# A change to a kernel

A Trainium2 kernel in raw Bass. Each change is traced through the code before it is run; then its result is given, and at the end why.

## The inputs

From the reference program:

~~~python
D_MODEL = 1024
BATCH = 1
SEQ = 256
DEPTH = 2
CTX_LEN = 256
GRID_W = 64
HEAD_DIM = 64
BRANCH_WIDTH = 512
N_BRANCH = 3
CONV_WIDTH = BRANCH_WIDTH
CONV_K = 3
NA_HEADS = BRANCH_WIDTH // HEAD_DIM
NA_WIDTH = NA_HEADS * HEAD_DIM
NA_ROWS_MAX = 8
NA_COLS = 16
NA_QCOL_BLOCK = 16
NA_KCOL_BLOCK = 32
SW_Q_HEADS = BRANCH_WIDTH // HEAD_DIM
SW_KV_HEADS = 2
SW_Q_WIDTH = SW_Q_HEADS * HEAD_DIM
SW_KV_WIDTH = SW_KV_HEADS * HEAD_DIM
SW_WINDOW = 128
SW_BLOCK = 128
ROPE_BASE = 10000.0
ROPE_AXIS_FREQS = HEAD_DIM // 4
N_EXPERTS = 16
EXPERT_FF = 1024
CAPACITY_FACTOR = 2
RMS_EPS = 1e-6
NEG = -1e30
IN_SPLITS = [CONV_WIDTH] * 3 + [NA_WIDTH] * 3 + [SW_Q_WIDTH, SW_KV_WIDTH, SW_KV_WIDTH] + [D_MODEL] * N_BRANCH
IN_WIDTH = 3 * CONV_WIDTH + 3 * NA_WIDTH + SW_Q_WIDTH + 2 * SW_KV_WIDTH + N_BRANCH * D_MODEL
kernel_name = 'hybrid_dit_conv_natten_swa_ec_moe'
_drawn_inputs = setup_inputs
def setup_inputs(seed: int = 0) -> dict:
    key = jax.random.key(seed)
    ks = jax.random.split(key, 19)
    D = D_MODEL
    def nrm(k, shape, scale):
        return jax.random.normal(k, shape, jnp.float32) * scale
    return {
        'x': nrm(ks[0], (BATCH, SEQ, D), 1.0),
        'c': nrm(ks[1], (BATCH, D), 1.0),
        'ctx': nrm(ks[2], (BATCH, CTX_LEN, D), 1.0),
        'c_ctx': nrm(ks[3], (D,), 1.0),
        'w_ada': nrm(ks[4], (DEPTH, D, 6 * D), 0.5 * D ** -0.5),
        'b_ada': nrm(ks[5], (DEPTH, 6 * D), 0.02),
        'g_mix': 1.0 + nrm(ks[6], (DEPTH, D), 0.02),
        'w_in': nrm(ks[7], (DEPTH, D, IN_WIDTH), D ** -0.5),
        'conv_w': nrm(ks[8], (DEPTH, CONV_K, CONV_WIDTH), CONV_K ** -0.5),
        'na_rpb': nrm(ks[9], (DEPTH, NA_HEADS, 2 * NA_ROWS_MAX - 1, 2 * NA_COLS - 1), 0.1),
        'sw_sink': nrm(ks[10], (DEPTH, SW_Q_HEADS), 0.5),
        'w_branch': nrm(ks[11], (DEPTH, N_BRANCH, BRANCH_WIDTH, D), BRANCH_WIDTH ** -0.5),
        'w_out': nrm(ks[12], (DEPTH, D, D), D ** -0.5),
        'g_ffn': 1.0 + nrm(ks[13], (DEPTH, D), 0.02),
        'w_router': nrm(ks[14], (DEPTH, D, N_EXPERTS), D ** -0.5),
        'w_exp_gate': nrm(ks[15], (DEPTH, N_EXPERTS, D, EXPERT_FF), D ** -0.5),
        'w_exp_up': nrm(ks[16], (DEPTH, N_EXPERTS, D, EXPERT_FF), D ** -0.5),
        'w_exp_down': nrm(ks[17], (DEPTH, N_EXPERTS, EXPERT_FF, D), EXPERT_FF ** -0.5),
        'g_final': 1.0 + nrm(ks[18], (D,), 0.02),
    }
def setup_inputs(seed=0):
    import zlib
    import numpy as np
    out = dict(_drawn_inputs(seed))
    spreads = {}
    factors = {'g_mix': 4.159, 'na_rpb': 45.019, 'sw_sink': 8.0, 'g_ffn': 5.275, 'g_final': 8.302}
    for name, (base, spread) in spreads.items():
        noise = np.random.default_rng([zlib.crc32(name.encode()), seed]).standard_normal(out[name].shape)
        drawn = base * np.exp(spread * noise) if base else spread * noise
        out[name] = __import__('jax').numpy.asarray(drawn.astype(out[name].dtype))
    for name, factor in factors.items():
        out[name] = (out[name] * factor).astype(out[name].dtype)
    return out
~~~

## The kernel

This version passes the check below. Parts that the changes do not touch are left out, as marked.

~~~python
from contextlib import ExitStack
import numpy as np
import concourse.bass as bass
from concourse import mybir
D = 1024
SEQ = 256
CTX = 256
TOK = SEQ + CTX
DEPTH = 2
GRID_W = 64
HD = 64
BW = 512
NE = 16
# ... lines 14 to 17 left out
NTT = TOK // 128
# ... lines 19 to 22 left out
SLOT = 4096
# ... lines 24 to 34 left out
NBLK = 3
# ... lines 36 to 83 left out
        self.bank = bank
        self.before = before
# ... lines 86 to 102 left out
        self.half = half
# ... lines 104 to 121 left out
        self.ns = ns
# ... lines 123 to 158 left out
class Plan:
# ... lines 160 to 174 left out
        self.sums = 0
# ... lines 176 to 185 left out
    def tile(self, act=False, dve=False, bank=None, counted=True):
# ... lines 187 to 189 left out
        if own:
            bank = self.turn % NBLK
# ... lines 192 to 213 left out
        before = [free] if free else [c for a, b, c in self.occupants if a < hi and lo < b]
# ... lines 215 to 235 left out
def make_plan():
# ... lines 237 to 292 left out
    def ada(l, c, loaded=None, buffer=0):
        def go():
            halves = loaded or [P.load([(0, (4, 512), ("w_ada", l, 512 * c, 512, 4 * r, 4))]) for r in range(2)]
            v, half = c // 2, c % 2
            mm = P.tile(dve=True)
# ... lines 298 to 309 left out
    def window_ada(l, c, pieces):
        mm = P.tile(act=True)
# ... lines 312 to 318 left out
    for l in range(DEPTH):
        P.layer = l
        last = l == DEPTH - 1
# ... lines 322 to 532 left out
        for p in range(KB):
# ... lines 534 to 537 left out
            sums = dpair(0, p)
# ... lines 539 to 541 left out
        for p in range(KB):
            nxt, atoms = qk("sw", p + 1) if p + 1 < KB else (None, [])
            sums = dpair(1, p)
            if last:
                mid = len(sums) // 2
                now = ((4,), (5, 6), (7,), (8,))[p]
                sums = sums[:mid] + [("call", ada(l, now[0]))] + sums[mid:] + [("call", ada(l, c)) for c in now[1:]]
# ... lines 549 to 604 left out
        ns = 1 if last else 2
# ... lines 606 to 720 left out
def hybrid_dit_kernel(nc, A, out):
# ... lines 722 to 728 left out
    with ctx:
# ... lines 730 to 740 left out
        R_X = region(16384)
        R_RING = region(NRING * 16384)
        R_HT = R_RING + 6 * 16384
        R_WS = region(8192 * NWS)
        R_MRG = region(16384)
        R_PT = region(12288)
        R_P = region(4096)
        R_BIAS = region(2048)
        R_GT = region(2048)
        R_QT = region(2048)
        R_VSW = region(2048)
        X = sb("X", [128, NTT, D], R_X)
# ... lines 753 to 780 left out
        FT = [sb(f"FT{i}", [128, TOK], R_P + 2048 * i) for i in range(2)]
# ... lines 782 to 788 left out
        XN = sb("XN", [128, NTT, D], R_MRG)
# ... lines 790 to 792 left out
        SQA = sb("SQA", [128, 512], R_BIAS)
# ... lines 794 to 811 left out
        STB = [sb(f"STB{i}", [128, SEQ], R_GT + 1024 * i) for i in range(2)]
        YE = sb("YE", [128, 512], R_WS + 18432)
        GF = sb("GF", [128, D], R_RING + 4 * SLOT)
        CONST = sb("CONST", [128, sum(CONST_W)], region(4 * sum(CONST_W)))
        at = [sum(CONST_W[:i]) for i in range(len(CONST_W) + 1)]
        IDENT = CONST[:, at[0]:at[1]]
# ... lines 818 to 835 left out
        SM = sb("SM", [128, 176], region(704))
        SS, VV, SD, RS, NW = (SM[:, 4 * i:4 * i + 4] for i in range(5))
# ... lines 838 to 848 left out
        SSP = SM[:, 112:128].rearrange("p (t i) -> p t i", i=4)
# ... lines 850 to 854 left out
        BANK = [ctx.enter_context(nc.psum_tensor(f"bank{i}", [128, 512], f32)) for i in range(8)]
        BLK, SB_, TB, PVB = BANK, BANK[3:5], BANK[5:7], BANK[7]
        GAB, UAB, XGB, HTB, YAB, SCB = BANK[0], BANK[1], BANK[2:4], BANK[4], BANK[5], BANK[6:8]
        LGB, LATE = BANK[7], BANK[4:7]
        def sem(name):
            return ctx.enter_context(nc.semaphore(name))
# ... lines 861 to 928 left out
        sc_ready = sem("sc_ready")
        x_added = sem("x_added")
        gf_in = sem("gf_in")
        gained = sem("gained")
        out_scaled = [sem(f"out_scaled{t}") for t in range(2)]
        dve_chain = sem("dve_chain")
        act_chain = sem("act_chain")
        zeroed = sem("zeroed")
        sem_named = {"dve_evicted": dve_evicted, "qk_ready": qk_ready, "mrg_ready": mrg_ready, "ht_ready": ht_ready, "pv_ready": pv_ready}
        w_in = [sem(f"w_in{j}") for j in range(NWIN)]
        expert_in = [sem(f"expert_in{j}") for j in range(max(NSL))]
# ... lines 940 to 945 stand in the diff
        def slot_pieces(l, i):
            j = ORDER[l][i]
            if j < NRING:
                return [ring[:, SLOT * j:SLOT * j + SLOT].rearrange("p (k n) -> p k n", k=4)]
            if j == NRING + 2:
                return [turned_rows[:], CONST[:, at[1]:at[1] + D].rearrange("p (k n) -> p k n", k=1)]
# ... lines 952 to 956 left out
            return ORDER[l][c % NSL[l]] == NRING + 1 and c + NSL[l] < NCH - 2
        def expert_row(l, c, k):
            pieces = slot_pieces(l, c % NSL[l])
            piece, r = [(piece, r) for piece in pieces for r in range(piece.shape[1])][k]
            return piece[:, r, :]
# ... lines 962 to 967 stand in the diff
        def released(t):
            return (dve_evicted, t.dve) if t.dve else (act_evicted, t.act)
        def source(ref):
            name, i, c0, n = ref[:4]
            a = A[name]
            if name == "w_branch":
                a = a.rearrange("l b k n -> (l b) k n")
            rows = slice(128 * ref[4], 128 * (ref[4] + ref[5])) if len(ref) > 4 else slice(None)
# ... lines 976 to 990 left out
        def x_tile(d, ntt):
            return X[:, 0:ntt, 128 * d:128 * d + 128]
        def bcast_rows(row):
            return bass.AP(tensor=row.tensor, offset=row.offset, ap=[[0, 128]] + list(row.ap))
        NCONST, NLATE = 10, DEPTH + 2
        block = ctx.enter_context(nc.Block())
        @block.sync
        def _(sp):
            sp.dma_start(IDENT, A["consts"][:, 0:128]).then_inc(const_in, 16)
            def load_expert(l, c, halves=None):
# ... lines 1001 to 1008 left out
                for i, to in enumerate(pieces):
# ... lines 1010 to 1013 left out
            for l in range(DEPTH + 1):
                for s in P.steps[l]:
                    if s.kind == "load":
# ... lines 1017 to 1020 left out
                        if s.chunk is P.chunks[1]:
                            sp.dma_start(X[:, 0:2, :], A["x"].rearrange("o (t p) d -> p (o t) d", p=128)).then_inc(x_in, 16)
                            sp.dma_start(X[:, 2:4, :], A["ctx"].rearrange("o (t p) d -> p (o t) d", p=128)).then_inc(ctx_in, 16)
                        if s.chunk is P.chunks[9]:
                            sp.dma_start(CONST[:, 128:], A["consts"][:, 128:]).then_inc(late_const_in, 16)
                            for l_ in range(DEPTH):
# ... lines 1027 to 1029 left out
                    elif s.kind == "gt2_bias":
                        sp.wait_ge(pv_ready, s.sets)
                        G = 2 * (s.l + 1)
                        rows, cols = 128 // G, D // G
# ... lines 1034 to 1051 left out
                    elif s.kind == "final":
                        sp.wait_ge(chunk_used, last_in_slot(DEPTH - 1, ORDER[DEPTH - 1].index(1)))
                        sp.dma_start(GF[:], bcast_rows(A["g_final"])).then_inc(gf_in, 16)
                        sp.wait_ge(out_scaled[0], 1)
                        sp.dma_start(out[0, 0:128, :], XN[:, 0, :]).then_inc(out_written, 16)
                        sp.wait_ge(out_written, 32)
        @block.gpsimd
        def _(pool):
# ... lines 1060 to 1068 left out
            pool.wait_ge(rpb_in, 16 * DEPTH)
# ... lines 1070 to 1075 left out
            pool.wait_ge(rpb_saved, 16 * DEPTH)
            for l in range(DEPTH):
                for s in P.steps[l]:
                    if s.kind == "bias":
# ... lines 1080 to 1082 left out
                        if l > waited_layer:
                            waited_layer = l
                            pool.wait_ge(x_added, ADD0[l])
# ... lines 1086 to 1126 left out
        def _(act):
            chain = [0]
            norms = [0]
            def link(ins):
                chain[0] += 1
                ins.then_inc(act_chain, 1)
                act.wait_ge(act_chain, chain[0])
            def norm(s):
                nc.scalar.activation(PRIME[:, 15 + norms[0]:16 + norms[0]], IDENT[:, 0:1], ACT.Sqrt)
                for i in range(s.ntt):
                    tt = i
                    if s.layer == DEPTH:
                        act.wait_ge(x_added, ADD0[DEPTH])
                    elif s.layer > 0:
                        tt = 2 * (i % 2) + i // 2
                        act.wait_ge(x_added, ADD0[s.layer] - ADDS[s.layer - 1] + 2 * (i + 1))
# ... lines 1143 to 1166 left out
            for l in range(DEPTH + 1):
                for s in P.steps[l]:
# ... lines 1169 to 1173 left out
                    elif kind == "split":
# ... lines 1175 to 1178 left out
                        elif s.layer and b.buffer == NWS - 1 and b.out == "ac" and b.i == NWS - 1:
                            act.wait_ge(x_added, ADD0[s.layer])
# ... lines 1181 to 1186 left out
                    elif kind == "presquare":
# ... lines 1188 to 1190 left out
                        for tt in range(s.ntt):
                            if s.d == 0:
                                part, junk = X[:, tt, 0:512], SQA[:]
                            else:
                                part, junk = X[:, tt, 512:768], SQA[:, 0:256]
# ... lines 1196 to 1200 left out
                    elif kind == "xt":
                        act.wait_ge(blk_ready, s.tile.ready)
                        nc.scalar.copy(XT[l][:, s.d, 0:SEQ * s.ns], BLK[s.tile.bank][:, 0:SEQ * s.ns]).then_inc(act_evicted, 1)
# ... lines 1204 to 1213 left out
                    elif kind == "done":
# ... lines 1215 to 1220 left out
                        elif b.out == "v":
                            if l == 0 and b.i == 1:
                                act.wait_ge(rpb_tiled, DEPTH)
# ... lines 1224 to 1280 left out
                    elif kind == "route":
# ... lines 1282 to 1286 left out
                        nc.scalar.activation(PRIME[:, 10 + l:11 + l], IDENT[:, 0:1], ACT.Exp)
                        act.wait_ge(dve_evicted, s.lt.dve)
                        nc.scalar.activation(AFF[:, :, 0:s.ns, :], AFF[:, :, 0:s.ns, :], ACT.Exp).then_inc(aff_exp, 1)
                        def late_bank(i):
                            a = s.early[i]
                            act.wait_ge(blk_ready, a.tile.ready)
                            nc.scalar.copy(MBW[l][i % 2][:], BLK[a.tile.bank][:]).then_inc(act_evicted, 1)
                        late_bank(0)
                        act.wait_ge(rs_ready, norms[0])
                        for tt in range(s.ns, s.ntt):
                            last = nc.scalar.activation(XN[:, tt, :], X[:, tt, :], ACT.Copy, scale=RS[:, tt:tt + 1])
# ... lines 1298 to 1302 left out
                    elif kind == "moe":
                        G = 2 if s.ns == 2 else 4
                        tw, nw = 128 // G, D // G
                        def keep(n):
                            for b in range(s.ns):
                                act.wait_ge(gathered, XG0[l] + s.ns * n + b + 1)
                                nc.scalar.copy(XG[b][:], XGB[b][:]).then_inc(xg_ready, 1)
                        keep(0)
                        for e in range(NE):
# ... lines 1312 to 1319 left out
                            hidt = HIDT[l][e % 2][:, :, 0:tw].rearrange("p (h c) t -> p c h t" if G == 2 else "p (c h) t -> p c h t", h=G)
                            nc.scalar.activation(hidt, HTB[:, 0:8 * tw].rearrange("p (c h t) -> p c h t", h=G, t=tw), ACT.Copy,
                                                 scale=0.5).then_inc(hidt_ready, 1)
                            act.wait_ge(gates_turned, e0 + 1)
                            nc.scalar.copy(STB[e % 2][:], HTB[:, 0:SEQ]).then_inc(stb_ready, 1)
# ... lines 1325 to 1336 stand in the diff
                        act.wait_ge(rs_ready, norms[0])
                        nc.scalar.activation(XN[:, 1, :], XN[:, 1, :], ACT.Copy, scale=RS[:, 1:2]).then_inc(out_scaled[1], 1)
                        act.wait_ge(out_scaled[1], 1)
                        act.dma_start(out[0, 128:256, :], XN[:, 1, :]).then_inc(out_written, 16)
        @block.vector
        def _(dve):
            chain = [0]
            counts = dict(norm=0, route=0)
            def link(ins):
                chain[0] += 1
                ins.then_inc(dve_chain, 1)
                dve.wait_ge(dve_chain, chain[0])
# ... lines 1349 to 1352 left out
            def root(ntt):
                n = counts["norm"]
                nc.vector.tensor_scalar(VV[:, 0:ntt], SS[:, 0:ntt], 1.0 / D, EPS, ALU.mult, ALU.add).then_inc(var_ready, 1)
                dve.wait_ge(var_ready, n)
                dve.wait_ge(std_ready, n)
                link(nc.vector.reciprocal(RS[:, 0:ntt], SD[:, 0:ntt]))
                link(nc.vector.tensor_tensor(NW[:, 0:ntt], RS[:, 0:ntt], RS[:, 0:ntt], ALU.mult))
                link(nc.vector.tensor_tensor(NW[:, 0:ntt], NW[:, 0:ntt], VV[:, 0:ntt], ALU.mult))
                link(nc.vector.tensor_scalar(NW[:, 0:ntt], NW[:, 0:ntt], -0.5, 1.5, ALU.mult, ALU.add))
                nc.vector.tensor_tensor(RS[:, 0:ntt], RS[:, 0:ntt], NW[:, 0:ntt], ALU.mult).then_inc(rs_ready, 1)
                dve.wait_ge(rs_ready, n)
            def finish_modulation(s, turned, sums, reduced, natural=False):
                reduced(nc.vector.tensor_reduce(sums, turned, AX.X, ALU.add))
                m = MOD[:, s.l, s.v, 4 * s.half:4 * s.half + 4, :]
                c0, g0 = 48 * s.l + 8 * s.v + 4 * s.half, 96 + 8 * s.l + 4 * s.half
                bias, gain = COLS[:, c0:c0 + 4], COLS[:, g0:g0 + 4]
                ffn = COLS[:, C_FFN:NCOLS].rearrange("p (k r) -> p r k", r=NROW3)
                if natural:
                    m, gain = SCN[:, 4 * s.half:4 * s.half + 4, :], COLS[:, g0 + 16:g0 + 20]
                elif s.v in (SH2, SC2):
                    bias, gain = ffn[:, 4 * s.l + 2 * (s.v - SH2) + s.half, :], ffn[:, 8 + 2 * s.l + s.half, :]
                bias, gain = (v.unsqueeze(2).broadcast_to((128, 4, 2)) for v in (bias, gain))
                add = nc.vector.tensor_tensor(m, sums, bias, ALU.add)
                if s.v in (SH1, SH2):
                    add.then_inc(mod_ready, 1)
                elif s.v == GT1:
                    link(add)
                    nc.vector.tensor_scalar(m, m, 0.5, None, ALU.mult).then_inc(mod_ready, 1)
                else:
                    link(add)
                    link(nc.vector.tensor_scalar(m, m, 1.0, None, ALU.add))
                    nc.vector.tensor_tensor(m, m, gain, ALU.mult).then_inc(mod_ready, 1)
            def by_column(bank):
                return bank[:].rearrange("p (k j c) -> p k c j", k=4, j=4)[:, :, 0:2, :]
            for l in range(DEPTH + 1):
                for s in P.steps[l]:
                    kind = s.kind
                    if kind == "pre":
                        link(nc.vector.memset(CS[:], 0.0))
                        dve.wait_ge(act_evicted, s.tile.act)
                        link(nc.vector.scalar_tensor_tensor(T2, TC, 1.0, COLS[:, C_COND:C_CONV], ALU.add, ALU.mult))
                        nc.vector.tensor_scalar(CS[:, :, 0:2].rearrange("p k s -> p s k"), T2.rearrange("p (s k) -> p s k", s=2),
                                                0.5, None, ALU.mult).then_inc(cs_ready, 1)
# ... lines 1396 to 1401 left out
                    elif kind == "ada":
                        dve.wait_ge(blk_ready, s.tile.ready)
                        nc.vector.tensor_copy(MB[s.buffer][:], BLK[s.tile.bank][:]).then_inc(dve_evicted, 1)
                    elif kind == "ada2":
                        if s.v == GT2V:
# ... lines 1407 to 1409 left out
                            nc.vector.tensor_tensor(g2, BLK[s.out[0].bank][64 * s.half:64 * s.half + 64, :], g2, ALU.add).then_inc(dve_evicted, 1)
# ... lines 1411 to 1423 left out
                    elif kind == "trmod":
                        dve.wait_ge(act_evicted, s.tile.act)
                        link(nc.vector.tensor_copy(HH[:, s.k, :], FT[s.k % 2][:]))
                        nc.vector.tensor_tensor(HL[:, s.k, :], FT[s.k % 2][:], HH[:, s.k, :].bitcast(f32), ALU.subtract).then_inc(ht_ready, 1)
                    elif kind == "done":
# ... lines 1429 to 1433 left out
                        if b.out == "ax":
# ... lines 1435 to 1438 left out
                            nc.vector.tensor_tensor(U[:, b.i, 0:ns, 1:SEQ + 1], t[:, 0:b.n].rearrange("p (s t) -> p s t", s=ns),
                                                    AC[:, b.i, 0:b.n].rearrange("p (s t) -> p s t", s=ns), ALU.mult).then_inc(dve_evicted, 1)
                        elif b.out == "ab":
# ... lines 1442 to 1450 left out
                            nc.vector.tensor_tensor(ct, ct, t[:, 0:b.n].rearrange("p (s t) -> p s t", s=ns), ALU.mult).then_inc(dve_evicted, 1)
# ... lines 1452 to 1456 left out
                        elif b.out == "nq":
                            dve.wait_ge(act_evicted, b.tile.act)
                            nc.vector.scalar_tensor_tensor(QS[b.p % 2][:, 1, 0:b.n], t[:, 0:b.n], HD ** -0.5,
                                                           QS[b.p % 2][:, 0, 0:b.n].bitcast(f32), ALU.mult, ALU.subtract).then_inc(dve_evicted, 1)
# ... lines 1461 to 1463 left out
                        elif b.out == "br":
                            dve.wait_ge(act_evicted, b.gate.tile.act)
                            g, m = GT[:, 0:b.n], MRG[l][:, b.d, 0:b.n]
                            if b.i == 0:
                                nc.vector.scalar_tensor_tensor(m, g, 1.0, t[:, 0:b.n], ALU.add, ALU.mult).then_inc(dve_evicted, 1)
                            else:
                                nc.vector.scalar_tensor_tensor(g, g, 1.0, t[:, 0:b.n], ALU.add, ALU.mult).then_inc(dve_evicted, 1)
# ... lines 1471 to 1476 left out
                    elif kind == "finish":
                        b = s.blk
                        ns = b.n // SEQ
                        if b.out == "v":
                            dve.wait_ge(blk_ready, b.out_tile.ready)
                            dst = V[:, :, 128 * b.i:128 * b.i + 128] if b.i < KB else VS[:]
                            nc.vector.tensor_copy(dst, BLK[b.out_tile.bank][:].rearrange("p (t c) -> p t c", t=NTT)).then_inc(dve_evicted, 1)
# ... lines 1484 to 1491 left out
                        elif b.out == "out":
                            dve.wait_ge(blk_ready, b.out_tile.ready)
                            xs = x_tile(b.d, 2 * ns)
                            nc.vector.tensor_tensor(xs, xs, BLK[b.out_tile.bank][:, 0:b.n].rearrange("p (t c) -> p t c", t=2 * ns), ALU.add).then_inc(dve_evicted, 1)
# ... lines 1496 to 1511 left out
                    elif kind == "router_bias":
                        dve.wait_ge(blk_ready, s.tile.ready)
                        nc.vector.tensor_reduce(SUMJ[:], IDENT.rearrange("p (j r) -> p r j", j=4), AX.X, ALU.add).then_inc(summer_ready, 1)
                        nc.vector.tensor_copy(BR, BLK[s.tile.bank][:, 0:2 * NE].rearrange("p (q e) -> p q e", q=2)).then_inc(dve_evicted, 1)
                    elif kind == "score":
                        for x in s.pair:
# ... lines 1518 to 1523 left out
                            if x.qt < 2:
# ... lines 1525 to 1532 left out
                                nc.vector.tensor_reduce(NM[u2], MX[u2], AX.X, ALU.max, negate=True).then_inc(max_ready, 1)
                            elif x.br == "na":
                                if x.u >= 2:
                                    dve.wait_ge(turn_ready, x.u - 1)
                                nc.vector.tensor_reduce(NM[u2], sc[:, 0:CTX], AX.X, ALU.max, negate=True).then_inc(max_ready, 1)
                            else:
# ... lines 1539 to 1541 left out
                                nc.vector.tensor_scalar(NM[u2], MX[u2][:, 0:1], sink, -1.0, ALU.max, ALU.mult).then_inc(max_ready, 1)
                    elif kind == "normalise":
# ... lines 1544 to 1556 left out
                        nc.vector.tensor_scalar(PB[u2][:, 0:n], PB[u2][:, 0:n], RSM[u2], None, ALU.mult).then_inc(norm_ready, 1)
                    elif kind == "o_low":
# ... lines 1559 to 1561 left out
                        cols = slice(SEQ * st.grp, SEQ * st.grp + SEQ)
                        nc.vector.tensor_tensor(OL[l][ob][:, st.p, cols], PVB[:, 0:SEQ], OH[l][ob][:, st.p, cols].bitcast(f32), ALU.subtract).then_inc(o_ready, 1)
                    elif kind == "route":
# ... lines 1565 to 1568 left out
                        link(nc.vector.tensor_reduce(SS[:, 0:ntt], SSP[:, 0:ntt, :], AX.X, ALU.add))
# ... lines 1570 to 1572 left out
                        link(nc.vector.tensor_tensor(lt, BLK[s.lt.bank][:, 0:NE * ntt].rearrange("p (t e) -> p t e", e=NE),
                                                     RS[:, 0:ntt].unsqueeze(2).broadcast_to((128, ntt, NE)), ALU.mult))
                        lq = lt.rearrange("p (q j) e -> p q j e", j=2)
                        link(nc.vector.tensor_tensor(lq, lq, BR[:, 0:ns, :].unsqueeze(2).broadcast_to((128, ns, 2, NE)), ALU.add))
                        link(nc.vector.tensor_reduce(RMX[:, 0:ntt], lt, AX.X, ALU.max, negate=True))
# ... lines 1578 to 1583 left out
                        link(nc.vector.tensor_reduce(rs, aff, AX.X, ALU.add))
                        link(nc.vector.reciprocal(RSUM[:, 0:ntt], RSUM[:, 0:ntt]))
                        nc.vector.tensor_tensor(aff, aff, rs.unsqueeze(3).broadcast_to((128, 2, ns, NE)), ALU.mult).then_inc(aff_ready, 1)
                        R = NE * ns
                        dve.wait_ge(blk_ready, s.at.ready)
                        nc.vector.tensor_copy(WK[0:R, :], BLK[s.at.bank][0:R, 0:SEQ]).then_inc(dve_evicted, 1)
# ... lines 1590 to 1595 left out
                        nc.vector.tensor_tensor(CODE[0:R, :], CUM[0:R, :], MASK[0:R, :], ALU.mult).then_inc(code_ready, 1)
                        dve.wait_ge(blk_ready, s.code.ready)
                        nc.vector.tensor_copy(CODT[l][:, :, 0:ns, :].rearrange("p j s e -> p j (s e)"),
                                              BLK[s.code.bank][:, 0:64].rearrange("p (j r) -> p j r", j=2)[:, :, 0:R]).then_inc(dve_evicted, 1)
# ... lines 1600 to 1605 left out
                        for i, a in enumerate(s.early):
                            dve.wait_ge(late_turned, a.turned)
                            if a.v == GT2V:
                                if i == 0:
                                    dve.wait_ge(gt2_in, 32 + 64)
                                for c in range(2):
                                    rows = slice(64 * a.half + 32 * c, 64 * a.half + 32 * c + 32)
# ... lines 1613 to 1615 left out
                    elif kind == "moe":
                        G = 2 if s.ns == 2 else 4
                        tw, nw = 128 // G, D // G
                        adds, add0, xe0 = ADDS[l], ADD0[l], 2 * NPAIR * l
                        def scale(n):
                            for h in range(2):
# ... lines 1622 to 1624 left out
                                if s.ns == 2:
                                    got = XGB[h][:].rearrange("p (a e t) -> p a e t", a=8, e=2)
                                else:
                                    got = XGB[0][:].rearrange("p (a h e t) -> p h a e t", a=4, h=2, e=2)[:, h]
                                nc.vector.tensor_tensor(rows, got, sc.unsqueeze(2).unsqueeze(3).broadcast_to((128, 4 * s.ns, 2, CAP)), ALU.mult).then_inc(xe_scaled, 1)
# ... lines 1630 to 1636 stand in the diff
                            else:
                                parts = [(0, c) for c in range(4)]
                            for i, (tile, c) in enumerate(parts):
                                dve.wait_ge(sc_ready, a0 + i + 1)
                                if s.ns == 2:
                                    xs, ys = X[:, tile, 512 * c:512 * c + 512], banks[i][:]
                                else:
                                    xs, ys = X[:, 0:2, 256 * c:256 * c + 256], banks[i][:].rearrange("p (j n) -> p j n", j=2)
                                nc.vector.tensor_tensor(xs, xs, ys, ALU.add).then_inc(x_added, 1)
# ... lines 1646 to 1651 left out
                        def weigh(e):
# ... lines 1653 to 1655 left out
                            for j in range(2):
                                for q in range(s.ns):
                                    last = nc.vector.tensor_scalar(sg[:, j, :, q, :], SLOTS.unsqueeze(1).broadcast_to((128, G, CAP)), CODT[l][:, j, q, e:e + 1],
                                                                   AFF[:, j, q, e:e + 1], ALU.is_equal, ALU.mult)
# ... lines 1660 to 1663 left out
                        for e in range(NE):
# ... lines 1665 to 1668 left out
                            nc.vector.scalar_tensor_tensor(TH[l][:, 0:nw], TH[l][:, 0:nw], 1.0, GAB[:, 0:nw], ALU.add, ALU.mult).then_inc(silu_ready, 1)
# ... lines 1670 to 1674 left out
                            nc.vector.tensor_tensor(HID[l][:, 0:nw], TH[l][:, 0:nw], UAB[:, 0:nw], ALU.mult).then_inc(hid_ready, 1)
                            if e % 2 == 0 and n < NPAIR:
                                scale(n)
                                if n + 2 < NPAIR:
                                    pick(n + 2)
                        add_rows(NE - 2)
# ... lines 1681 to 1693 stand in the diff
            def open_tile(t):
                if t.before is not None:
                    sem_, v = released(t.before)
                    pe.wait_ge(sem_, v)
                return BLK[t.bank]
            def modulation(s, halves=(0, 1)):
                t = open_tile(s.tile) if 0 in halves else BLK[s.tile.bank]
                for kk in halves:
# ... lines 1702 to 1704 left out
                    for j in range(4):
                        last = mm(t[32 * j:32 * j + 32, :], CS[:, 4 * kk + j, :], w[:, j, :], start=kk == 0, stop=kk == 1,
                                  tile_position=(0, 32 * j))
# ... lines 1708 to 1710 left out
            for l in range(DEPTH):
                first_block = True
                for s in P.steps[l]:
                    kind = s.kind
                    if kind == "pre":
                        pe.wait_ge(const_in, 16 * NCONST)
                        t = open_tile(s.tile)
                        nc.tensor.transpose(t[:, 0:NROW1], ROWS[0:NROW1, 0, :], IDENT[0:NROW1, 0:NROW1])
                        nc.tensor.transpose(t[:, NROW1:C_FFN], ROWS[0:NROW2, 1, :], IDENT[0:NROW2, 0:NROW2])
                        for k in range(4):
                            last = nc.tensor.transpose(t[:, C_FFN + NROW3 * k:C_FFN + NROW3 * k + NROW3], ROWS3[:, k::4], IDENT[0:NROW3, 0:NROW3])
# ... lines 1722 to 1725 left out
                    elif kind == "xt":
                        pe.wait_ge(dve_evicted, s.blk.out_tile.dve)
                        t = open_tile(s.tile)
                        for tt in range(2 * s.ns):
                            last = nc.tensor.transpose(t[:, 128 * tt:128 * tt + 128], x_tile(s.d, 2 * s.ns)[:, tt, :], IDENT)
                        last.then_inc(blk_ready, 1)
                        xt_act = s.tile.act
                    elif kind == "logits":
# ... lines 1734 to 1737 left out
                        for j in range(4):
                            last = mm(LGB[32 * j:32 * j + 32, 0:n], WS2[:, 4 * s.d + j, :, :].rearrange("p q e -> p (q e)"), XT[l][:, 4 * s.d + j, 0:n],
                                      start=s.d == 0, stop=s.d == 1, tile_position=(0, 32 * j))
                        if s.d == 1:
                            last.then_inc(logits_ready, 1)
                    elif kind == "router_bias":
                        t = open_tile(s.tile)
                        for k in range(KD):
                            last = mm(t[:, 0:2 * NE], SLOTS[:, 0:1].broadcast_to((128, 128)), SHW[:, k, :, :].rearrange("p q e -> p (q e)"),
                                      start=k == 0, stop=k == KD - 1)
                        last.then_inc(blk_ready, 1)
                    elif kind == "ada2":
                        pe.wait_ge(dve_evicted, s.tile.dve)
                        if s.v == GT2V:
                            t = open_tile(s.out[0])
                            mm(t[:], SELB[:, 1, :], MB[s.buffer][:], start=True, stop=True).then_inc(blk_ready, 1)
                        else:
                            t = open_tile(s.out[0])
                            for k in range(4):
                                cols = slice(k, 512, 4) if s.v in (SH2, SC2) else slice(128 * k, 128 * k + 128)
# ... lines 1758 to 1794 left out
                    elif kind == "finish":
# ... lines 1796 to 1802 left out
                        elif b.out in ("sk", "sq"):
# ... lines 1804 to 1807 left out
                            mm(t[:, 0:SEQ], ROT, QT[:, 0:SEQ], start=True, stop=True).then_inc(rot_ready, 1)
                    elif kind == "score":
# ... lines 1810 to 1814 left out
                        for i, (qp, kp) in enumerate(((0, 0), (0, 1), (1, 0))):
                            for x in s.pair:
                                rows = slice(64 * x.hh, 64 * x.hh + 64)
                                k = KS[x.p % 2][rows, kp, k0:TOK] if x.br == "na" else dup[rows, kp, x.p // 2, k0:TOK]
                                last = mm(SB_[x.u % 2][:, 0:x.nk], QS[x.p % 2][rows, qp, q0:q0 + 128], k, start=i == 0, stop=i == 2,
                                          tile_position=(64 * x.hh, 0))
# ... lines 1821 to 1830 left out
                    elif kind == "pv":
# ... lines 1832 to 1836 left out
                        for c in range(n):
                            for hh in range(2):
# ... lines 1839 to 1841 left out
                                last = mm(PVB[64 * hh:64 * hh + 64, 0:SEQ], v, buf[:, hh, c, :], start=c == 0, stop=c == n - 1,
                                          tile_position=(0, 64 * hh))
                        last.then_inc(pv_ready, 1)
                    elif kind == "route":
# ... lines 1846 to 1874 left out
                        for j in range(2):
                            last = nc.tensor.transpose(t[:, 32 * j:32 * j + R], CODE[0:R, 128 * j:128 * j + 128], IDENT[0:R, 0:R])
                        last.then_inc(blk_ready, 1)
                    elif kind == "moe":
                        G = 2 if s.ns == 2 else 4
                        tw, nw = 128 // G, D // G
                        adds, add0, xg0, xe0 = ADDS[l], ADD0[l], XG0[l], 2 * NPAIR * l
                        xep = XEP[s.ns - 1]
                        def gather(n):
# ... lines 1884 to 1890 left out
                            if s.ns == 2:
                                parts = [[(XGB[h][64 * q:64 * q + 64, :], q, 2 * q, h, 64 * q) for q in range(2)] for h in range(2)]
                            else:
                                parts = [[(XGB[0][64 * h:64 * h + 64, :], 0, 0, h, 64 * h) for h in range(2)]]
                            for side in parts:
                                for j in range(2):
                                    for bank, q, tt, h, at_ in side:
                                        last = mm(bank, SELP[n % 2][:, j, q, :, :].rearrange("p e t -> p (e t)"), XN[:, tt + j, 512 * h:512 * h + 512],
                                                  start=j == 0, stop=j == 1, tile_position=(0, at_))
                                last.then_inc(gathered, 1)
                        def turn_rows(n):
                            for b in range(s.ns):
                                pe.wait_ge(xg_ready, xg0 + s.ns * n + b + 1)
                                for k in range(4):
                                    last = nc.tensor.transpose(XGB[b][:, 128 * k:128 * k + 128], XG[b][:, k::4], IDENT)
                                last.then_inc(xt_turned, 1)
                        def product(out_bank, stationary, c0, spread, rows=None, between=None):
                            for k in range(KD):
# ... lines 1909 to 1918 left out
                                for g in range(G):
                                    last = mm(out_bank[tw * g:tw * g + tw, 0:nw], stationary(k), w[:, g::G] if spread else w[:, nw * g:nw * g + nw],
                                              start=k == 0, stop=k == KD - 1, tile_position=(0, tw * g))
                                if k % 4 == 3:
                                    last.then_inc(chunk_used, 1)
                                elif k % 4 == 1 and by_halves(l, c):
                                    last.then_inc(half_used, 1)
                                if between:
                                    between(k)
                        def scatter(e, first, n):
                            e0, a0, banks = NE * l + e, add0 + adds * e, scatter_banks(e, s.ns)
# ... lines 1930 to 1935 stand in the diff
                                if s.ns == 2:
                                    j, q, c = i // 4, i // 2 % 2, i % 2
                                    rows = slice(64 * c + 32 * q, 64 * c + 32 * q + 32)
                                    last = mm(banks[i][:], STB[e % 2][rows, 128 * j:128 * j + 128], YE[rows, :], start=True, stop=True,
                                              tile_position=(64 * c + 32 * q, 0))
                                else:
                                    rows = slice(32 * i, 32 * i + 32)
                                    for j in range(2):
                                        last = mm(banks[i][:, 256 * j:256 * j + 256], STB[e % 2][rows, 128 * j:128 * j + 128], YE[rows, 0:256],
                                                  start=True, stop=True, tile_position=(32 * i, 0))
                                last.then_inc(sc_ready, 1)
# ... lines 1947 to 1956 left out
                        def turn_hidden(e):
# ... lines 1958 to 1961 left out
                            if 1 < e < NE - 1:
                                pe.wait_ge(x_added, add0 + adds * (e - 1))
                            for c in range(8 // G):
                                cols = slice(c, 512, 4) if G == 2 else slice(128 * c, 128 * c + 128)
                                last = nc.tensor.transpose(HTB[:, 128 * c:128 * c + 128], HID[l][:, cols], IDENT)
                            last.then_inc(hid_turned, 1)
                        def turn_gates(e):
# ... lines 1969 to 1971 left out
                            for j in range(2):
                                last = nc.tensor.transpose(HTB[:, 128 * j:128 * j + 128], SELG[l][:, j, :], IDENT)
                            last.then_inc(gates_turned, 1)
                        def down(e, between=None):
                            if NE * l + e:
                                pe.wait_ge(ye_ready, NE * l + e)
                            if 0 < e < NE - 1:
                                pe.wait_ge(x_added, add0 + adds * e)
# ... lines 1980 to 1982 left out
                        gather(0)
                        turn_rows(0)
                        for e in range(NE):
                            n = e // 2 + 1
                            product(GAB, chosen(e), GATE_AT[e], G == 4, e // 2 if e % 2 == 0 else None, scatter_between(e - 2) if e > 1 else None)
# ... lines 1988 to 1993 stand in the diff
                                down(e - 1, lambda k: turn_hidden(e) if k == 3 else None)
                            else:
                                turn_hidden(e)
                            turn_gates(e)
                        scatter(NE - 2, 0, 4)
                        down(NE - 1, scatter_between(NE - 2))
                        scatter(NE - 1, 0, adds)
# ... lines 2001 to 2020 left out
~~~

## The check

Each version is built for the chip and then run in the instruction-level simulator with its race detector on. The run must end, and the outputs must be finite and agree with the reference within bounds. A version can fail by a data race, a semaphore race, a deadlock, NaN or inf, wrong values, a read of memory that it has not written, or a refusal by the build. The simulator fills memory that was never written with NaN and refuses most reads of bytes that still belong to an earlier tile.

## Change 1, to the kernel above

~~~diff
--- before.py
+++ after.py
@@ -940,6 +940,7 @@
         tail_in = [sem(f"tail_in{j}") for j in range(8)]
         chunk_used = sem("chunk_used")
         half_used = sem("half_used")
+        first_quarters = sem("first_quarters")
         NS = [2] * (DEPTH - 1) + [1]
         ADDS = [4 * n for n in NS]
         ADD0 = [NE * sum(ADDS[:l]) for l in range(DEPTH + 1)]
@@ -962,6 +963,8 @@
         NPAIR = NE // 2
         XG0 = [NPAIR * sum(NS[:l]) for l in range(DEPTH + 1)]
         def scatter_banks(e, ns):
+            if ns == 1 and e >= NE - 2:
+                return [SCB[0], SCB[1], XGB[0], XGB[1]]
             if e < NE - 1:
                 return ([SCB[0], SCB[1]] + ([HTB, YAB] if e < NE - 2 else [GAB, UAB])) * ns
             return ([GAB, UAB, XGB[0], XGB[1], HTB, SCB[0], SCB[1], YAB] if ns == 2 else [GAB, UAB, XGB[0], XGB[1]])
@@ -1325,12 +1328,12 @@
                     elif kind == "final":
                         s.ntt = 2
                         nc.scalar.activation(PRIME[:, 15 + norms[0]:16 + norms[0]], IDENT[:, 0:1], ACT.Sqrt)
-                        for half in range(2):
-                            act.wait_ge(x_added, ADD0[DEPTH] - 2 + 2 * half)
-                            for t in range(2):
-                                last = nc.scalar.activation(FT[t][:], X[:, t, 512 * half:512 * half + 512], ACT.Square, accum_out=SSP[:, t, half:half + 1])
-                                if half == 0:
-                                    link(last)
+                        sums = scatter_banks(NE - 1, 1)
+                        for i, junk in enumerate((FT[0][:], FT[1][:], XN[:, 0, 0:512], XN[:, 0, 512:1024])):
+                            act.wait_ge(sc_ready, ADD0[DEPTH] - 3 + i)
+                            last = nc.scalar.activation(junk, sums[i][:], ACT.Square, accum_out=SSP[:, i // 2, i % 2:i % 2 + 1])
+                            if i < 3:
+                                link(last)
                         last.then_inc(sq_ready, 1)
                         root(s)
                         act.wait_ge(gained, 1)
@@ -1630,7 +1633,11 @@
                         def add_rows(e):
                             e0, a0 = NE * l + e, add0 + adds * e
                             dve.wait_ge(chunk_used, NCH * l + DOWN_AT[e] + 2)
+                            if s.ns == 1 and e == NE - 1:
+                                dve.wait_ge(sc_ready, a0)
                             nc.vector.tensor_tensor(YE[:, 0:nw], YAB[:, 0:nw], GT2[l][:, 0:nw], ALU.mult).then_inc(ye_ready, 1)
+                            if s.ns == 1 and e >= NE - 2:
+                                return
                             banks = scatter_banks(e, s.ns)
                             if s.ns == 2:
                                 parts = [(2 * q + j, c) for j in range(2) for q in range(2) for c in range(2)]
@@ -1681,13 +1688,20 @@
                         add_rows(NE - 1)
                     elif kind == "final":
                         counts["norm"] += 1
-                        dve.wait_ge(x_added, ADD0[DEPTH])
+                        sums = scatter_banks(NE - 1, 1)
+                        dve.wait_ge(sc_ready, ADD0[DEPTH])
                         dve.wait_ge(gf_in, 16)
-                        nc.vector.tensor_tensor(XN[:, 1, :], X[:, 1, :], GF[:], ALU.mult).then_inc(gained, 1)
+                        for half in range(2):
+                            cols = slice(512 * half, 512 * half + 512)
+                            last = nc.vector.tensor_tensor(XN[:, 1, cols], sums[2 + half][:], GF[:, cols], ALU.mult)
+                        last.then_inc(gained, 1)
                         dve.wait_ge(sq_ready, counts["norm"] - counts["route"])
                         link(nc.vector.tensor_tensor(SS[:, 0:2], SSP[:, 0:2, 0], SSP[:, 0:2, 1], ALU.add))
                         root(2)
-                        nc.vector.scalar_tensor_tensor(XN[:, 0, :], X[:, 0, :], RS[:, 0:1], GF[:], ALU.mult, ALU.mult).then_inc(out_scaled[0], 1)
+                        for half in range(2):
+                            cols = slice(512 * half, 512 * half + 512)
+                            last = nc.vector.scalar_tensor_tensor(XN[:, 0, cols], sums[half][:], RS[:, 0:1], GF[:, cols], ALU.mult, ALU.mult)
+                        last.then_inc(out_scaled[0], 1)
         @block.tensor
         def _(pe):
             mm = nc.tensor.matmul
@@ -1930,6 +1944,14 @@
                             if first == 0:
                                 pe.wait_ge(ye_ready, e0 + 1)
                                 pe.wait_ge(stb_ready, min(e0 + 2, NE * l + NE))
+                            if s.ns == 1 and e >= NE - 2:
+                                for i, j in ((0, 0), (2, 0), (1, 1), (3, 1), (1, 0), (3, 0), (0, 1), (2, 1)):
+                                    if (i, j) == (1, 0):
+                                        pe.wait_ge(first_quarters, 4 * (e - NE + 3))
+                                    last = mm(banks[2 * j + i // 2][:, 256 * (i % 2):256 * (i % 2) + 256], STB[e % 2][32 * i:32 * i + 32, 128 * j:128 * j + 128],
+                                              YE[32 * i:32 * i + 32, 0:256], start=False, stop=e == NE - 1 and i % 2 != j, tile_position=(32 * i, 0))
+                                    last.then_inc(sc_ready if i % 2 != j else first_quarters, 1)
+                                return
                             if a0 + first:
                                 pe.wait_ge(x_added, a0 + first)
                             for i in range(first, first + n):
@@ -1988,6 +2010,10 @@
                             if e % 2 == 0 and n < NPAIR:
                                 gather(n)
                             product(UAB, chosen(e), UP_AT[e], G == 4)
+                            if s.ns == 1 and e == NE - 1:
+                                pe.wait_ge(x_added, add0 + adds * (NE - 2))
+                                for i, bank in enumerate(scatter_banks(e, s.ns)):
+                                    mm(bank[:], IDENT, X[:, i // 2, 512 * (i % 2):512 * (i % 2) + 512], start=True, stop=False)
                             if e % 2 == 0 and n < NPAIR:
                                 turn_rows(n)
                             if e:
~~~

### Trace

1. The hunks, in order.
- H1: new semaphore `first_quarters`.
- H2: `scatter_banks` returns `[SCB[0], SCB[1], XGB[0], XGB[1]]`, that is banks 6, 7, 2, 3, for `ns == 1`, e = 14 and 15.
- H3: ScalarE "final" squares those four banks instead of `X`, waits on `sc_ready`, and uses `FT[0]`, `FT[1]` and both halves of `XN[:, 0, :]` as junk.
- H4: VectorE `add_rows(15)` waits `sc_ready >= a0`. For e = 14 and 15 it returns after the `YE` write, so it does no adds and no `x_added` increments.
- H5: VectorE "final" waits `sc_ready >= ADD0[DEPTH]` and reads `sums[2]`, `sums[3]` into `XN[:, 1]`, later `sums[0]`, `sums[1]` into `XN[:, 0]`.
- H6: TensorE `scatter` for e = 14 and 15 issues eight accumulating matmuls, incrementing `first_quarters` or `sc_ready`.
- H7: at e = 15 TensorE waits on `x_added` and seeds the four banks with `X` through `IDENT`, `start=True`.

2. Numbers. NS = [2, 1], ADDS = [8, 4], ADD0 = [0, 128, 192]. In layer 1, `add0` = 128 and `adds` = 4, so a0 = 184 for e = 14 and 188 for e = 15. `x_added` now ends at 184, after e = 0..13.

3. Can every `x_added` wait still be met?
- `turn_hidden`, with `1 < e < NE - 1`, needs at most 128 + 4·13 = 180.
- `down`, with `0 < e < NE - 1`, needs at most 184.
- H7 needs 128 + 56 = 184. The scatter of e = 13 is issued inside `product(GAB, ...)` at e = 15 through `scatter_between(13)`, ahead of the seed.
- `act.wait_ge(x_added, ADD0[DEPTH])` stands in `norm` under `s.layer == DEPTH`. The printed "final" branch calls `root(s)`, not `norm`.
- The old waits at 190 and 192 are the removed ones.
VectorE's order around `add_rows(13)` is partly left out. The printed waits all fit under 184.

4. How often is `scatter(14, ...)` called? The tail reads `scatter(NE - 2, 0, 4)`, `down(NE - 1, scatter_between(NE - 2))`, `scatter(NE - 1, 0, adds)`. H6 ignores `first` and `n`, so a second call for e = 14 would add twice. The body of `scatter_between` is left out. With `adds` = 4 the first call already covers all four parts, and the question cannot be taken further from the printed lines.

5. Counts in H6. The pairs (0,0), (2,0), (1,1), (3,1) have `i % 2 == j` and increment `first_quarters`. They go to banks[0], [1], [2], [3], on row tiles 0, 64, 32, 96, so all four banks differ. The wait is 4·(14 − 16 + 3) = 4 for e = 14 and 8 for e = 15. The pairs (1,0), (3,0), (0,1), (2,1) then go to banks[0], [1], [2], [3] and increment `sc_ready`. That gives 185..188 for e = 14 and 189..192 for e = 15, in bank order. The wait separates different row tiles on one bank within an expert. Between experts, `ye_ready >= e0 + 1` for e = 15 follows VectorE's new wait `sc_ready >= 188`. That wait also protects `YE` from being rewritten while e = 14 reads it.

6. Values. `banks[2j + i//2]`, columns 256·(i % 2), holds token tile j and model columns 256·i. The seed puts `X[:, i // 2, 512·(i % 2)...]` in bank i, which is the same layout. The seed writes the whole bank on 128 partitions with `start=True`. The Trainium skill, "PSUM — Partial Sum Buffer", states that such a matmul sets the written bits on its outputs, so the later matmuls without the start flag add. `SSP[:, i // 2, i % 2]` matches the sum `SSP[:, 0:2, 0] + SSP[:, 0:2, 1]`. The arithmetic is consistent.

7. Are the banks free for the seed? Banks 6 and 7 were last read by VectorE's adds for e = 13, and `x_added >= 184` covers them. The last gather is n = 7 at e = 12, since n = 8 at e = 14 fails `n < NPAIR`. With `ns == 1` only `XGB[0]` is used in it. VectorE's `scale(7)` runs in trip e = 12, and its result feeds the product for e = 14. Nothing printed writes banks 2 and 3 after that until the seed.

8. The final reads, engine against engine. ScalarE runs:
- i = 0: wait 189, read bank 6, `link`.
- i = 1: wait 190, read bank 7, `link`.
- i = 2: wait 191, read bank 2 (`sums[2]`), `link`.
- i = 3: wait 192, read bank 3 (`sums[3]`), then increment `sq_ready`.

VectorE waits `sc_ready >= 192` and `gf_in >= 16`, then reads `sums[2][:]` (bank 2) and `sums[3][:]` (bank 3) on all 128 partitions. Its wait on `sq_ready` comes after those two instructions. ScalarE's wait on `gained` comes after `root(s)`, which is after its squares.

Does anything order ScalarE's reads of banks 2 and 3 against VectorE's? Both sides wait only on TensorE's semaphore, and `link` touches only `act_chain`. Increments 189..192 come from four back-to-back matmuls. ScalarE works through four linked 512-column activations while VectorE starts on banks 2 and 3 at 192. No semaphore joins the two engines in that window.

The same PSUM page states that two engines on one bank and quadrant collide, a ScalarE read with a VectorE read included. It describes an error status with wrong data for the readers. The old code had both engines reading `X` in SBUF, where that rule does not apply. The move to PSUM creates an unordered pair on bank 2 and another on bank 3.

9. Remaining places.
- VectorE's reads of banks 6 and 7 follow `dve.wait_ge(sq_ready, ...)`, so they are ordered after ScalarE.
- `XN[:, 0]` is written as junk by ScalarE and then by VectorE after the same wait.
- `XN[:, 1]` is scaled by ScalarE after `gained`.
- `XN[:, 0]` was last read by `gather(7)`, ahead of the matmul whose completion gives 191.
- Each new VectorE instruction has one PSUM tensor input, which is legal.
- The seed is fp32 [128, 512], one bank.
- `first_quarters` is waited on only at 4 and 8, each time with no later increment issued, so no other increment can meet the wait.

10. Weighing. Operands are legal, the counts close, and the values map correctly, so the run should reach the final stage. There ScalarE's Square and VectorE's multiply read banks 2 and 3 with nothing between them, and the missing order holds on every schedule. Two doubts remain. One is whether a read against a read on a bank is reported, and the PSUM page counts it as a collision. The other is the unseen `scatter_between`. The forecast is a PSUM bank conflict, reported as a data race.

Verdict before the run: it fails with a data race (chance of passing: 30 in 100).

### Result

The version failed with a data race.

~~~text
PsumBankConflict: PSUM bank conflict (core 0): Activation READ(bank2) and the earlier DVE READ(bank2) both use PSUM bank 2, partitions 0-31, and nothing orders them: the earlier instruction is DVE instruction #1728 and engine Activation is only synchronized with DVE instructions through #1727.
Prior Instruction I-6850 : DVE TensorTensor wait:S[gf_in]>=16 out=[dt.float32@XN_107_set+1024:[[4096, 128], [1, 512]]] in=[dt.float32@bank2_set:[[512, 128], [1, 512]], dt.float32@GF_149_set:[[1024, 128], [1, 512]]] op=AluOpType.mult 
Current Instruction I-3419 : ACT Activation wait:S[sc_ready]>=191 out=[dt.float32@XN_107_set:[[4096, 128], [1, 512]], dt.float32@SM_160_set+116:[[176, 128], [1, 1]]] in=[dt.float32@bank2_set:[[512, 128], [1, 512]], 0, 1, 0] func=ActivationFunctionType.Square  update:S[act_chain]++1
~~~

## Trying a fix

Step 8 found it: the Activation read with `sc_ready` >= 191 is the Square of `sums[2]`, and DVE #1728 is the `gained` multiply on bank 2. Bank 3 has the same gap. Moving VectorE's existing `sq_ready` wait ahead of both multiplies orders both pairs.

~~~diff
--- before.py
+++ after.py
@@ -1691,4 +1691,5 @@
                         sums = scatter_banks(NE - 1, 1)
                         dve.wait_ge(sc_ready, ADD0[DEPTH])
+                        dve.wait_ge(sq_ready, counts["norm"] - counts["route"])
                         dve.wait_ge(gf_in, 16)
                         for half in range(2):
@@ -1696,5 +1697,4 @@
                             last = nc.vector.tensor_tensor(XN[:, 1, cols], sums[2 + half][:], GF[:, cols], ALU.mult)
                         last.then_inc(gained, 1)
-                        dve.wait_ge(sq_ready, counts["norm"] - counts["route"])
                         link(nc.vector.tensor_tensor(SS[:, 0:2], SSP[:, 0:2, 0], SSP[:, 0:2, 1], ALU.add))
                         root(2)
~~~

The last Square raises `sq_ready` after three linked ones, so VectorE's multiplies on banks 2 and 3 now follow every ScalarE read. The Squares wait only on `sc_ready`; ScalarE needs `gained` later, so no cycle of waits appears. Counts and values do not change. The unseen `scatter_between(NE - 2)` could still repeat the accumulation, a fault that the first report may have hidden, but the run did reach the final stage. A pass is likely. Chance of passing: 85 in 100.

The patched version passed the check.

The run confirms that moving the `sq_ready` wait removes the conflict on bank 2 and that nothing behind it fails; the patched version was not run on a chip.

The patch cures the fault. It gives up the overlap of VectorE's two multiplies with the four Squares. "The Squares wait only on `sc_ready`" is false: `link` also waits on `act_chain`. The doubt over `scatter_between` rested on left-out lines. DVE #1728 is the first of the two multiplies; `gained` is raised by the second, on bank 3.

## Why change 1 failed

The rule comes from the Trainium skill, "PSUM — Partial Sum Buffer": two engines on one bank and quadrant at once collide, read against read included. In the kernel before change 1 both engines read `X` in SBUF, outside that rule.

Where the two reads overlap on a chip, the run ends with status 1004 and the readers mostly get wrong data (this version was not run on a chip).

The trace in hindsight. Step 8 decided it. Its words "Both sides wait only on TensorE's semaphore" are false: VectorE also waits `gf_in >= 16`, a DMA semaphore, which orders nothing against ScalarE.

The result settles that the checker reports a read against a read. The second pair, on bank 3, was not reported; the patched version orders it through `sq_ready`. That version keeps the new `scatter` branch, so the double add raised in step 4 does not show in the simulator.

Steps 3, 4 and 7 rested on left-out lines: VectorE's order around `add_rows(13)`, the body of `scatter_between`, and VectorE's `n` for `scale(7)`.

To carry over. When a change moves an operand that two engines use out of SBUF and into PSUM, list each engine's reads and writes per bank and 32-partition quadrant. Then look for an order, by one semaphore or a chain of them, between any two engines that use the same bank and quadrant. Both waiting on the producing matmul does not order them.
